# A change to a kernel

A Trainium2 kernel in Tile. Each change is traced through the code before it is run; then its result is given, and at the end why.

## The inputs

From the reference program:

~~~python
D_MODEL = 2048
BATCH = 1
SEQ = 256
DEPTH = 2
N_MIXERS = 3
D_FF = 4 * D_MODEL
NORM_EPS = 1e-6
ROPE_THETA = 500000.0
ROPE_FRACTION = 4
NEG_INF = -1e30
NSA_HEAD_DIM = 128
NSA_HEADS = D_MODEL // NSA_HEAD_DIM
NSA_KV_GROUPS = 4
NSA_CMP_BLOCK = 32
NSA_CMP_STRIDE = 16
NSA_SEL_BLOCK = 64
NSA_TOP_N = 16
NSA_WINDOW = 512
NSA_WIN_BLOCK = 128
NSA_QUERY_CHUNK = 64
NSA_FORCE_BONUS = 1e4
NSA_IN = (NSA_HEADS + 6 * NSA_KV_GROUPS) * NSA_HEAD_DIM + 3 * NSA_HEADS
GLA_HEADS = 4
GLA_KEY_DIM = D_MODEL // 2 // GLA_HEADS
GLA_VAL_DIM = D_MODEL // GLA_HEADS
GLA_GATE_RANK = 16
GLA_TAU = 16.0
GLA_CHUNK = 64
GLA_IN = GLA_HEADS * (2 * GLA_KEY_DIM + 2 * GLA_VAL_DIM) + GLA_GATE_RANK
SWA_HEAD_DIM = 64
SWA_HEADS = D_MODEL // SWA_HEAD_DIM
SWA_KV_HEADS = 4
SWA_WINDOW = 128
SWA_BLOCK = 128
SWA_IN = (SWA_HEADS + 2 * SWA_KV_HEADS) * SWA_HEAD_DIM
N_A = (DEPTH + N_MIXERS - 1) // N_MIXERS
N_B = (DEPTH + N_MIXERS - 2) // N_MIXERS
N_C = DEPTH // N_MIXERS
def setup_inputs(seed: int = 0) -> dict:
    key = jax.random.key(seed)
    keys = iter(jax.random.split(key, 32))
    def normal(shape, scale):
        return scale * jax.random.normal(next(keys), shape, jnp.float32)
    def gain(shape):
        return jnp.ones(shape, jnp.float32) + normal(shape, 0.05)
    nd = NSA_HEAD_DIM
    return {
        "x": normal((BATCH, SEQ, D_MODEL), 1.0),
        "norm_mix": gain((DEPTH, D_MODEL)),
        "norm_mlp": gain((DEPTH, D_MODEL)),
        "mlp_w_up": normal((DEPTH, D_MODEL, D_FF), D_MODEL ** -0.5),
        "mlp_w_down": normal((DEPTH, D_FF, D_MODEL), D_FF ** -0.5),
        "nsa_w_in": normal((N_A, D_MODEL, NSA_IN), D_MODEL ** -0.5),
        "nsa_w_out": normal((N_A, NSA_HEADS * nd, D_MODEL), (NSA_HEADS * nd) ** -0.5),
        "nsa_q_norm": gain((N_A, nd)),
        "nsa_k_norm": gain((N_A, 3, nd)),
        "nsa_cmp_pe": normal((N_A, 2, NSA_CMP_BLOCK, nd), 0.1),
        "nsa_cmp_w1": normal((N_A, 2, NSA_CMP_BLOCK * nd, nd), (NSA_CMP_BLOCK * nd) ** -0.5),
        "nsa_cmp_w2": normal((N_A, 2, nd, nd), nd ** -0.5),
        "gla_w_in": normal((N_B, D_MODEL, GLA_IN), D_MODEL ** -0.5),
        "gla_w_gate_up": normal((N_B, GLA_GATE_RANK, GLA_HEADS * GLA_KEY_DIM), GLA_GATE_RANK ** -0.5),
        "gla_b_gate": normal((N_B, GLA_HEADS * GLA_KEY_DIM), 0.01),
        "gla_o_norm": gain((N_B, GLA_VAL_DIM)),
        "gla_w_out": normal((N_B, GLA_HEADS * GLA_VAL_DIM, D_MODEL), (GLA_HEADS * GLA_VAL_DIM) ** -0.5),
        "swa_w_in": normal((N_C, D_MODEL, SWA_IN), D_MODEL ** -0.5),
        "swa_w_out": normal((N_C, SWA_HEADS * SWA_HEAD_DIM, D_MODEL), (SWA_HEADS * SWA_HEAD_DIM) ** -0.5),
        "swa_q_norm": gain((N_C, SWA_HEAD_DIM)),
        "swa_k_norm": gain((N_C, SWA_HEAD_DIM)),
        "swa_sinks": normal((N_C, SWA_HEADS), 0.5),
    }
def setup_inputs(seed=0):
    import zlib
    import numpy as np
    out = dict(_drawn_inputs(seed))
    spreads = {}
    factors = {'nsa_q_norm': 5.045, 'nsa_k_norm': 5.561, 'gla_b_gate': 8.0, 'gla_o_norm': 3.089}
    for name, (base, spread) in spreads.items():
        noise = np.random.default_rng([zlib.crc32(name.encode()), seed]).standard_normal(out[name].shape)
        drawn = base * np.exp(spread * noise) if base else spread * noise
        out[name] = __import__('jax').numpy.asarray(drawn.astype(out[name].dtype))
    for name, factor in factors.items():
        out[name] = (out[name] * factor).astype(out[name].dtype)
    return out
~~~

## The kernel

This version passes the check below. Parts that the changes do not touch are left out, as marked.

~~~python
import math
from contextlib import ExitStack
import numpy as np
import concourse.bass as bass
import concourse.tile as tile
from concourse import mybir
from concourse._compat import with_exitstack
F32 = mybir.dt.float32
F32R = mybir.dt.float32r
U8 = mybir.dt.uint8
AF = mybir.ActivationFunctionType
ALU = mybir.AluOpType
AX = mybir.AxisListType
P = 128
T = 256
NT = 2
D = 2048
KT = 16
NB = 4
DFF = 8192
EPS = 1e-6
NEG = -1e30
SCALE = P ** -0.5
GELU_C = math.sqrt(2.0 / math.pi)
class Plan:
    MARGIN = 250.0
    def __init__(self):
        self.t = {"pe": 0.0, "act": 0.0, "dve": 0.0, "pool": 0.0}
        self.done = {}
        self.slots = {}
        self.held = {}
        self.streams = []
    def key(self, ap):
        return ap.tensor.name
    def ready(self, *aps):
        return max([self.done.get(self.key(x), 0.0) for x in aps], default=0.0) + self.MARGIN
    def run(self, eng, cost, outs, ins):
        t = max([self.t[eng], self.t["pe"]] + [self.done.get(self.key(x), 0.0) + 60.0 for x in ins
                                               if x is not None and not isinstance(x, (int, float))])
        if eng == "pe":
            t = max([self.t["pe"]] + [self.done.get(self.key(x), 0.0) + 60.0 for x in ins])
        self.t[eng] = t + cost
        for o in outs:
            self.done[self.key(o)] = self.t[eng]
        return self.t[eng]
    def pool(self, tag, n):
        self.slots[tag] = [0.0] * n
    def can(self, needs):
        return all(sum(f <= self.t["pe"] for f in self.slots[tag]) >= n for tag, n in needs.items())
    def take(self, tag, ap):
        s = self.slots[tag]
        i = min(range(len(s)), key=lambda j: s[j])
        assert s[i] < 1e12, tag
        s[i] = 1e13
        self.held[self.key(ap)] = (tag, i)
    def give(self, ap, t=None):
        tag, i = self.held.pop(self.key(ap))
        self.slots[tag][i] = (self.t["pe"] if t is None else t) + 100.0
    def spawn(self, gen):
        s = {"gen": gen, "ready": 0.0, "need": {}, "done": False}
        self.streams.append(s)
        self._step(s)
        return s
    def _step(self, s):
        try:
            r = next(s["gen"])
            s["ready"], s["need"] = r if isinstance(r, tuple) else (r, {})
        except StopIteration:
            s["done"] = True
            self.streams.remove(s)
    def tick(self, slack=2500.0):
        taken = set()
        for s in list(self.streams):
            if max(self.t["act"], self.t["dve"]) > self.t["pe"] + slack:
                return
            if s["ready"] <= self.t["pe"]:
                if not (taken & set(s["need"])) and self.can(s["need"]):
                    self._step(s)
                else:
                    taken |= {tag for tag, n in s["need"].items() if not self.can({tag: n})}
    def drain(self, s):
        while not s["done"]:
            before = [(id(q), q["ready"], q["need"]) for q in self.streams]
            self.tick(1e9)
            if before == [(id(q), q["ready"], q["need"]) for q in self.streams]:
                self.t["pe"] += 50.0
                self.stuck = getattr(self, "stuck", 0) + 1
                assert self.stuck < 40000, [(q["gen"].__name__, q["gen"].gi_frame.f_lineno, q["ready"] - self.t["pe"], q["need"]) for q in self.streams] + [(k, v) for k, v in self.slots.items()]
    def wait(self, needs):
        while not all(sum(f < 1e12 for f in self.slots[tag]) >= n for tag, n in needs.items()):
            self.tick(1e9)
            self.t["pe"] += 50.0
            self.stuck = getattr(self, "stuck", 0) + 1
            assert self.stuck < 40000, (needs, [(q["gen"].__name__, q["gen"].gi_frame.f_lineno, q["ready"] - self.t["pe"], q["need"]) for q in self.streams] + [(k, v) for k, v in self.slots.items()])
@with_exitstack
def trunk_kernel(ctx: ExitStack, tc: tile.TileContext, a: dict, out: bass.AP):
    nc = tc.nc
    PS = bass.MemoryType.PSUM
    ctx.enter_context(tc.manual_schedule())
    W = Plan()
    uid = [0]
    def nm(s):
        uid[0] += 1
        return f"{s}_{uid[0]}"
    const = ctx.enter_context(tc.tile_pool(name="const", bufs=1))
    xpool = ctx.enter_context(tc.tile_pool(name="xpool", bufs=1))
    opool = ctx.enter_context(tc.tile_pool(name="opool", bufs=7))
    wraw = ctx.enter_context(tc.tile_pool(name="wraw", bufs=3))
    wsp = ctx.enter_context(tc.tile_pool(name="wsp", bufs=3))
    small = ctx.enter_context(tc.tile_pool(name="small", bufs=2))
    zpool = ctx.enter_context(tc.tile_pool(name="zpool", bufs=1))
    pacc = ctx.enter_context(tc.tile_pool(name="pacc", bufs=4, space=PS))
    paux = ctx.enter_context(tc.tile_pool(name="paux", bufs=4, space=PS))
    W.pool("aux", 4)
    W.pool("acc", 4)
    W.pool("op", 7)
    def free(ap):
        n = 1
        for d in ap.shape[1:]:
            n *= d
        return n
    def in_psum(ap):
        return W.key(ap).startswith("ps")
    def mm(dst, lhsT, rhs, **kw):
        n = free(rhs)
        if lhsT.dtype == F32R:
            c = n / 2.4 + 3 if n >= 128 else 107.0
        else:
            c = max(4 * n / 2.4 + 3, 214.0)
        W.run("pe", c, [dst], [lhsT, rhs])
        nc.tensor.matmul(dst, lhsT, rhs, skip_group_check=True, **kw)
    def transpose(dst, src, idn):
        W.run("pe", 56.0 if src.dtype == F32R else 110.0, [dst], [src])
        nc.tensor.transpose(dst, src, idn)
    def act(dst, src, func, bias=None, scale=None, acc=None):
        c = free(src) * 0.833 + (60 if in_psum(src) else 100)
        kw = {}
        outs = [dst]
        ins = [src]
        for k, v in (("bias", bias), ("scale", scale)):
            if v is not None:
                kw[k] = v
                if not isinstance(v, float):
                    c += 95
                    ins.append(v)
        if acc is not None:
            kw["accum_out"] = acc
            outs.append(acc)
            c += 95
        W.run("act", c, outs, ins)
        nc.scalar.activation(dst, src, func, **kw)
    def copy(dst, src):
        W.run("act", free(src) * 0.833 + (60 if in_psum(src) else 100), [dst], [src])
        nc.scalar.copy(dst, src)
    def tt(dst, x, y, op):
        W.run("dve", free(dst) * 1.042 + 75, [dst], [x, y])
        nc.vector.tensor_tensor(dst, x, y, op=op)
    def stt(dst, x, s, y, op0, op1):
        W.run("dve", free(dst) * 1.042 + 75, [dst], [x, s, y])
        nc.vector.scalar_tensor_tensor(dst, x, s, y, op0=op0, op1=op1)
    def ts(dst, x, s1, s2, op0, op1=None):
        W.run("dve", free(dst) * (1.042 if in_psum(x) else 0.53) + 100, [dst], [x, s1, s2])
        if op1 is None:
            nc.vector.tensor_scalar(dst, x, s1, None, op0=op0)
        else:
            nc.vector.tensor_scalar(dst, x, s1, s2, op0=op0, op1=op1)
    def vcopy(dst, src):
        W.run("dve", free(dst) * (1.042 if in_psum(src) else 0.53) + 75, [dst], [src])
        nc.vector.tensor_copy(dst, src)
    def reduce(dst, src, op, negate=False):
        W.run("dve", free(src) * 1.042 + 75, [dst], [src])
        nc.vector.tensor_reduce(dst, src, axis=AX.X, op=op, negate=negate)
    def recip(dst, src):
        W.run("dve", free(dst) * 8.3 + 75, [dst], [src])
        nc.vector.reciprocal(dst, src)
    def rpow(dst, src):
        W.run("pool", 2000.0, [dst], [src])
        nc.gpsimd.tensor_tensor(dst, src, mhalf[:src.shape[0], :free(src)], op=ALU.pow)
    def evac_split(hi, lo, src, scale):
        act(hi, src, AF.Copy, scale=scale)
        stt(lo, src, scale, hi.bitcast(F32), ALU.mult, ALU.subtract)
    def aux(shape, dtype=F32):
        t = paux.tile(shape, dtype, tag="aux", name=nm("psx"))
        W.take("aux", t)
        return t
    def acc():
        W.wait({"acc": 2})
        r = []
        for _ in range(NT):
            t = pacc.tile([P, 512], F32, tag="acc", name=nm("psa"))
            W.take("acc", t)
            r.append(t)
        return r
    def give(*aps):
        for x in aps:
            W.give(x, max(W.t["act"], W.t["dve"], W.t["pe"]))
    def slotted(pool, tag, n):
        W.pool(tag, n)
        def alloc(shape, dtype=F32):
            t = pool.tile(list(shape), dtype, tag=tag, name=nm(tag), bufs=n)
            W.take(tag, t)
            return t
        return alloc
    def operand():
        W.wait({"op": 1})
        t = opool.tile([P, 4, 2, T], F32R, tag="op", name=nm("op"))
        W.take("op", t)
        return t
    cid = const.tile([P, P + 4 * KT], F32, name="cid")
    nc.sync.dma_start(cid, a["cid"])
    ident = cid[:, 0:P]
    gains = cid[:, P:].rearrange("p (w k) -> p w k", k=KT)
    mhalf = const.tile([P, 8], F32, name="mhalf")
    nc.gpsimd.memset(mhalf, -0.5)
    xs = [xpool.tile([P, NT, 512], F32, name=f"xs{n}") for n in range(NB)]
    class Weights:
        AHEAD = 2
        def __init__(self, units):
            self.units = units
            self.raws = {}
            self.parts = {}
            self.loaded = 0
            self.cut = 0
            self.used = 0
        def load(self):
# ... lines 226 to 229 left out
            raw = wraw.tile([P, 2048], F32, tag="raw", name=nm("raw"))
            if m is None and i < 2:
                for h in range(2):
                    nc.sync.dma_start(raw[:, h * 1024:(h + 1) * 1024], ap[:, h * 1024:(h + 1) * 1024])
            elif m is None:
                nc.sync.dma_start(raw, ap)
            else:
                nc.sync.dma_start(raw[:, :KT * m], ap)
            self.raws[i] = raw
            self.loaded += 1
        def split(self):
            i = self.cut
            u, half = i // 2, i % 2
            if u >= len(self.units):
                return
            raw = self.raws[u]
            m = self.units[u][1]
            if m is None:
                src = raw[:, half * 1024:(half + 1) * 1024]
                hi = wsp.tile([P, 1024], F32R, tag="wh", name=nm("wh"))
                lo = wsp.tile([P, 1024], F32R, tag="wl", name=nm("wl"))
# ... lines 251 to 253 left out
            else:
                rv = raw[:, :KT * m].rearrange("p (k m) -> p k m", m=m)[:, 8 * half:8 * half + 8, :]
                w = wsp.tile([P, 8, 2, m], F32R, tag="wh", name=nm("wh"))
                copy(w[:, :, 0, :], rv)
# ... lines 258 to 260 left out
            if half == 1:
                del self.raws[u]
                self.load()
        def next(self):
            while self.cut <= self.used + self.AHEAD and self.cut < 2 * len(self.units):
                self.split()
            r = self.parts.pop(self.used)
            self.used += 1
            return r
    units = []
    for b in range(10):
        units += [(a["nsa_in"][b, kg], None) for kg in range(4)]
        if b == 3:
            units.append((a["nsa_gate"], 48))
    for half in range(2):
        units += [(a["nsa_out"][n, 2 * half + j], None) for n in range(NB) for j in range(2)]
    def mlp_units(layer):
        u = [(a["mlp_up"][layer, f], None) for f in range(8)]
        for c in range(8):
            if c < 7:
                u += [(a["mlp_up"][layer, 8 * (c + 1) + f], None) for f in range(8)]
            u += [(a["mlp_down"][layer, c, n, j], None) for n in range(NB) for j in range(2)]
        return u
    units += mlp_units(0)
    units.append((a["gla_lr"], 16))
    units += [(a["gla_in"][b, kg], None) for b in range(12) for kg in range(4)]
    units += [(a["gla_out"][n, kg], None) for n in range(NB) for kg in range(4)]
    units += mlp_units(1)
    weights = Weights(units)
    def mode_a(op, ps, kts, before=None):
        k0, k1 = kts[0], kts[-1]
        for i in range(0, len(kts), 2):
# ... lines 293 to 297 left out
            for t in range(NT):
                for j, kt in enumerate(pair):
# ... lines 300 to 303 left out
                    xl = o[:, kt % 4, 1, t * P:(t + 1) * P]
                    mm(ps[t], xh, wh, start=(kt == k0), stop=False)
                    mm(ps[t], xh, wl, start=False, stop=False)
                    mm(ps[t], xl, wh, start=False, stop=(kt == k1))
                    W.tick()
    def gate_product(m, op, before=None):
        W.wait({"aux": 1})
        ps = aux([P, 512])
        for hf in range(2):
            w = weights.next()
            for k in range(8):
                kt = 8 * hf + k
                if before is not None:
                    before(kt)
                mm(ps[:2 * m, :], w[:, k, :, :].rearrange("p a m -> p (a m)"),
                   op[kt // 4][:, kt % 4, :, :].rearrange("p a b -> p (a b)"), start=(kt == 0), stop=(kt == KT - 1))
        ga = zpool.tile([P, T], F32, tag="junk", name=nm("ga"))
        copy(ga[:2 * m, :], ps[:2 * m, 0:T])
        gz = zpool.tile([P, T], F32, tag="gz", name=nm("gz"))
# ... lines 323 to 326 left out
    def transposed(src, cols):
        pt = aux([P, 2, NT, P])
        for j, c in enumerate(cols):
            for t in range(NT):
                transpose(pt[:, j, t, :], src[:, t, c:c + P], ident)
        return pt
    class Prep:
        def __init__(self, which):
            self.which = which
            self.op = [None] * NB
            self.st = [None] * NB
            self.ss = small.tile([P, NT, NB], F32, tag="ss", name=nm("ss"))
        def start(self, n):
            self.st[n] = W.spawn(self.block(n))
        def block(self, n):
# ... lines 342 to 344 left out
            for jj in range(2):
                yield 0.0, {"aux": 1}
                pt = transposed(xs[n], [(2 * jj + j) * P for j in range(2)])
                for j in range(2):
                    k = 2 * jj + j
                    g = gains[:, self.which, 4 * n + k:4 * n + k + 1]
                    evac_split(o[:, k, 0, :], o[:, k, 1, :], pt[:, j, :, :].rearrange("p t k -> p (t k)"), g)
                give(pt)
            self.sq[n] = W.spawn(self.squares(n))
        sq = {}
        def squares(self, n):
            for t in range(NT):
                yield 0.0
                junk = zpool.tile([P, 512], F32, tag="junk", name=nm("junk"))
                act(junk, xs[n][:, t, :], AF.Square, acc=self.ss[:, t, n:n + 1])
        def before(self, kt):
            if kt % 4 == 0 and not self.st[kt // 4]["done"]:
                W.drain(self.st[kt // 4])
        def free(self):
            for o in self.op:
                W.give(o)
        def mean(self):
            for n in range(NB):
                W.drain(self.sq[n])
            ms = small.tile([P, NT], F32, tag="ms", name=nm("ms"))
            reduce(ms, self.ss, ALU.add)
            ts(ms, ms, 1.0 / D, EPS, ALU.mult, ALU.add)
            return ms
        def rstd(self):
            r = small.tile([P, NT], F32, tag="rstd", name=nm("rstd"))
            rpow(r, self.mean())
            return r
    def mlp(prep, after, last):
        op = prep.op
        with tc.tile_pool(name="mlpz", bufs=2) as zp:
            def do_up(c):
                hts = []
                for f in range(8):
                    if f % 4 == 0:
                        if c % 2:
                            ht = operand()
                        else:
                            ht = zp.tile([P, 4, 2, T], F32R, tag="ht", name=nm("ht"))
                        hts.append(ht)
                    W.wait({"aux": 1})
                    ps = aux([P, 512])
                    for half in range(2):
                        hi, lo = weights.next()
                        for j in range(8):
# ... lines 394 to 396 left out
                            o = op[kt // 4]
                            mm(ps, hi[:, j * P:(j + 1) * P], o[:, kt % 4, :, :].rearrange("p a b -> p (a b)"),
                               start=(kt == 0), stop=False)
                            mm(ps[:, T:2 * T], lo[:, j * P:(j + 1) * P], o[:, kt % 4, 0, :], start=False,
                               stop=(kt == KT - 1))
                            if j % 2:
                                W.tick()
                    zt = zp.tile([P, T], F32, tag="zt", name=nm("zt"))
                    copy(zt, ps[:, 0:T])
                    zz = zp.tile([P, T], F32, tag="zz", name=nm("zz"))
                    tt(zz, ps[:, T:2 * T], zt, ALU.add)
                    give(ps)
                    zr = zp.tile([P, T], F32, tag="zr", name=nm("zr"))
# ... lines 410 to 413 left out
            def do_down(c, hts, r2):
                for n in range(NB):
                    ps = acc()
                    mode_a(hts, ps, list(range(8)))
                    for t in range(NT):
                        stt(xs[n][:, t, :], ps[t], r2[:, t:t + 1], xs[n][:, t, :], ALU.mult, ALU.add)
                        if last and c == 7:
                            nc.sync.dma_start(out[t * P:(t + 1) * P, n * 512:(n + 1) * 512], xs[n][:, t, :])
                    give(*ps)
                    if c == 7 and after is not None:
                        after.start(n)
                if c % 2:
                    for ht in hts:
                        W.give(ht)
            cur = do_up(0)
            r2 = small.tile([P, NT], F32, tag="r2", name=nm("r2"))
            recip(r2, prep.mean())
            for c in range(8):
                nxt = do_up(c + 1) if c < 7 else None
                if c == 6:
                    prep.free()
                do_down(c, cur, r2)
                cur = nxt
    def nsa(prep, after):
        op = prep.op
        G, HPG = 4, 4
        with tc.tile_pool(name="nsa1", bufs=1) as s1, tc.tile_pool(name="nsa2", bufs=1) as s2:
            t4 = slotted(s2, "t4", 2)
            qtile = slotted(s2, "qT", 4)
            ptile = slotted(s2, "p", 2)
            pttile = slotted(s2, "pT", 2)
            rtile = slotted(s2, "rope", 1)
            cst = {}
            def constants():
                identr = s1.tile([P, P], F32R, name="identr")
                vcopy(identr, ident)
                maskf = t4([P, 288])
                nc.gpsimd.dma_start(maskf, a["nsa_mask"])
                maskr = s1.tile([P, 288], F32R, name="maskr")
                cs = zpool.tile([P, NT, 2, 32], F32, tag="gz", name="cs")
                nc.gpsimd.dma_start(cs, a["rope_tok"])
                csc = s1.tile([64, 2, 32], F32, name="csc")
                nc.gpsimd.dma_start(csc, a["rope_cmp"])
                gb = s1.tile([P, 4, 32], F32, name="gb")
                nc.gpsimd.dma_start(gb, a["nsa_g"][:, 0:32].partition_broadcast(P))
                gcol = s1.tile([P, 4], F32, name="gcol")
                nc.gpsimd.dma_start(gcol, a["nsa_gT"])
                nc.gpsimd.memset(gcol[0:32, :], 1.0)
                w2 = s1.tile([P, 2, P], F32, name="w2")
                nc.gpsimd.dma_start(w2, a["cmp_w2"])
                pe = s1.tile([P, 2, 32], F32, name="pe")
                nc.gpsimd.dma_start(pe, a["cmp_pe"])
                stack = s1.tile([96, 48], F32, name="stack")
                nc.gpsimd.dma_start(stack, a["gate_stack"])
                vsel = s1.tile([48, 2], F32, name="vsel")
                nc.gpsimd.dma_start(vsel, a["cmp_sel"])
                cst.update(identr=identr, maskr=maskr, gcol=gcol, w2=w2, pe=pe, stack=stack, vsel=vsel,
                           maskf=maskf, cs=cs, csc=csc, gb=gb)
            def tables():
# ... lines 473 to 477 left out
                for w in (0, 2, 3):
                    tb = s1.tile([P, 2, NT, 32], F32, name=f"tab{w}")
                    def bc(lo, hi):
                        return gb[:, w, lo:hi].unsqueeze(1).to_broadcast([P, NT, hi - lo])
# ... lines 482 to 486 left out
                tabc = s1.tile([64, 2, 32], F32, name="tabc")
# ... lines 488 to 491 left out
            def factors():
                rstd = prep.rstd()
                r2d = s1.tile([P, NT], F32, name="r2d")
                tt(r2d, rstd, rstd, ALU.mult)
                ts(r2d, r2d, 1.0 / P, None, ALU.mult)
                rhalf = s1.tile([P, NT], F32, name="rhalf")
                ts(rhalf, rstd, 0.5, None, ALU.mult)
                cst.update(rstd=rstd, r2d=r2d, rhalf=rhalf)
            kT = [s1.tile([P, 2, 528], F32R, name=f"kT{g}") for g in range(G)]
            vv = [s1.tile([P, 2, NT, 512], F32R, name=f"vv{i}") for i in range(2)]
            vC = s1.tile([48, G, P], F32R, name="vC")
            gt = s1.tile([P, NT, 48], F32, name="gt")
            def proj(before=None):
                ps = acc()
                mode_a(op, ps, list(range(KT)), before)
                return ps
            def normed(dst, ps):
                rstd, r2d = cst["rstd"], cst["r2d"]
                f = small.tile([P, NT, HPG], F32, tag="f", name=nm("f"))
# ... lines 511 to 514 left out
                for t in range(NT):
                    for h in range(HPG):
                        sq = zpool.tile([P, P], F32, tag="sq", name=nm("sq"), bufs=2)
# ... lines 518 to 522 left out
                f2 = small.tile([P, NT * HPG], F32, tag="f2", name=nm("f2"))
                rpow(f2, f.rearrange("p t h -> p (t h)"))
                yield W.ready(f2)
                fo = small.tile([P, NT, HPG], F32, tag="fo", name=nm("fo"))
# ... lines 527 to 532 left out
            def rope(tile_, tb):
                v = tile_.rearrange("p t (h d) -> p t h d", d=P)
                nh = v.shape[2]
                rt = rtile([P, 2, NT, nh, 32])
                ra, rb = rt[:, 0], rt[:, 1]
                def bc(w, lo, hi):
                    return tb[:, w, :, lo:hi].unsqueeze(2).to_broadcast([P, NT, nh, hi - lo])
                tt(ra, v[:, :, :, 0:32], bc(0, 0, 32), ALU.mult)
                tt(rb[:, :, :, 0:16], v[:, :, :, 16:32], bc(1, 0, 16), ALU.mult)
                tt(rb[:, :, :, 16:32], v[:, :, :, 0:16], bc(1, 16, 32), ALU.mult)
                tt(v[:, :, :, 0:32], ra, rb, ALU.add)
                W.give(rt, W.t["dve"])
# ... lines 545 to 555 left out
                        kv = kT[g0 + j][:, :, 16:528].rearrange("p a (t b k) -> p a t b k", b=2, k=P)
                        evac_split(kv[:, 0, :, br, :], kv[:, 1, :, br, :], pt[:, j, :, :],
                                   cst["gcol"][:, 2 + br:3 + br])
                    give(pt)
                W.give(kn)
            def values(ps, v):
                for t in range(NT):
                    evac_split(v[:, 0, t, :], v[:, 1, t, :], ps[t], cst["rstd"][:, t:t + 1])
                    give(ps[t])
            def compress(ps, which):
                yield 0.0, {"t4": 2}
                kc = t4([P, NT, 512])
                kcT = t4([P, G, T])
                while "rstd" not in cst:
                    yield 0.0
                for t in range(NT):
                    act(kc[:, t, :], ps[t], AF.Copy, scale=cst["rstd"][:, t:t + 1])
                    W.give(ps[t], W.t["act"])
                for gg in range(2):
                    yield W.ready(kc), {"aux": 1}
                    pt = transposed(kc, [(2 * gg + j) * P for j in range(2)])
                    vcopy(kcT[:, 2 * gg:2 * gg + 2, :], pt.rearrange("p j t k -> p j (t k)"))
                    give(pt)
                W.give(kc)
                raws = []
                for u in range(2):
                    yield 0.0, {"pT": 1}
                    raw = pttile([P, 1024])
                    nc.sync.dma_start(raw, a["cmp_w1"][which, u])
                    W.done[W.key(raw)] = W.t["pe"] + 9000.0
                    raws.append(raw)
                yield 0.0, {"aux": 1}
                ph = aux([P, 512])
                for u in range(4):
                    yield W.ready(kcT), {"qT": 1}
                    blk = qtile([P, 8, G, 16])
                    nc.gpsimd.memset(blk[:, :, :, 15:16], 0.0)
                    W.run("pool", 300.0, [blk], [])
                    for g in range(G):
                        src = kcT[:, g, 8 * u:]
                        src = bass.AP(tensor=src.tensor, offset=src.offset,
                                      ap=[list(src.ap[0]), [1, 8], [16, 15]])
                        tt(blk[:, :, g, 0:15], src,
                           cst["pe"][:, which, 8 * u:8 * u + 8].unsqueeze(2).to_broadcast([P, 8, 15]), ALU.add)
                    if u == 3:
                        W.give(kcT, W.t["dve"])
                    yield W.ready(blk, raws[u])
                    for l in range(8):
                        mm(ph[:, 0:64], raws[u][:, l * P:(l + 1) * P],
                           blk[:, l, :, :].rearrange("p g c -> p (g c)"),
                           start=(u == 0 and l == 0), stop=(u == 3 and l == 7))
                        if l == 3:
                            yield 0.0
                    W.give(blk)
                    W.give(raws[u])
                    if u < 2:
                        yield 0.0, {"pT": 1}
                        raw = pttile([P, 1024])
                        nc.sync.dma_start(raw, a["cmp_w1"][which, u + 2])
                        W.done[W.key(raw)] = W.t["pe"] + 9000.0
                        raws.append(raw)
                sq = zpool.tile([P, 64], F32, tag="gl1", name=nm("gl"))
                act(sq, ph[:, 0:64], AF.Square)
                xh = zpool.tile([P, 64], F32, tag="gl2", name=nm("gl"))
                act(xh, ph[:, 0:64], AF.Copy, scale=0.5)
                W.give(ph, W.t["act"])
                yield W.ready(xh)
                ts(sq, sq, 2 * 0.044715, 2.0, ALU.mult, ALU.add)
                tt(sq, sq, xh, ALU.mult)
                yield W.ready(sq)
                th = zpool.tile([P, 64], F32, tag="gl3", name=nm("gl"))
                act(th, sq, AF.Tanh, scale=GELU_C)
                yield W.ready(th)
                ge = zpool.tile([P, 64], F32, tag="gl4", name=nm("gl"))
                stt(ge, th, 1.0, xh, ALU.add, ALU.mult)
                w2 = cst["w2"]
                if which == 0:
                    yield W.ready(ge), {"aux": 1}
                    pk = aux([P, 512])
                    mm(pk[:64, 0:P], ge, w2[:, 0, :], start=True, stop=True)
                    sqk = zpool.tile([64, P], F32, tag="sq", name=nm("sqk"), bufs=2)
                    ssk = small.tile([64, 1], F32, tag="ssk", name=nm("ssk"))
                    act(sqk, pk[:64, 0:P], AF.Square, acc=ssk)
                    kk = s1.tile([64, P], F32, name="kk")
                    copy(kk, pk[:64, 0:P])
# ... lines 641 to 643 left out
                    rk = small.tile([64, 1], F32, tag="rk", name=nm("rk"))
# ... lines 645 to 647 left out
                    ra = zpool.tile([64, 32], F32, tag="gl1", name=nm("rca"))
                    rb = zpool.tile([64, 32], F32, tag="gl2", name=nm("rcb"))
# ... lines 650 to 661 left out
                else:
                    ge3 = zpool.tile([P, G, 3, 16], F32, tag="sq", name="ge3", bufs=2)
# ... lines 664 to 666 left out
                    for g in range(G):
                        mm(pv[:48, g * P:(g + 1) * P], ge3[:, g, :, :].rearrange("p a c -> p (a c)"),
                           w2[:, 1, :], start=True, stop=True)
                    vh = ptile([48, 512], F32R)
                    copy(vh, pv[:48, :])
                    yield W.ready(vh)
                    vl = zpool.tile([48, 512], F32, tag="junk", name="vl")
# ... lines 674 to 678 left out
            def gate():
                gz = gate_product(48, op)
                def rest():
                    yield W.ready(gz), {"aux": 1}
                    pt = aux([P, 512])
                    for t in range(NT):
                        mm(pt[:, t * 48:(t + 1) * 48], gz[:96, t * P:(t + 1) * P], cst["stack"], start=True, stop=True)
                    for t in range(NT):
                        act(gt[:, t, :], pt[:, t * 48:(t + 1) * 48], AF.Tanh, scale=cst["rhalf"][:, t:t + 1])
                    W.give(pt, W.t["act"])
                    yield W.ready(gt)
                    ts(gt, gt, 0.5, 0.5, ALU.mult, ALU.add)
                return W.spawn(rest())
            def queries(ps, g, heads):
# ... lines 693 to 697 left out
                for w in first_wait:
                    while not w["done"]:
                        yield 0.0
                yield 0.0, {"op": 1}
                oT = operand()
                oTs[g] = oT
                for hh in range(2):
                    yield W.ready(qs), {"aux": 1, "qT": 2}
                    pt = transposed(qs, [(2 * hh + j) * P for j in range(2)])
                    for j in range(2):
                        qT = qtile([P, 2, T], F32R)
                        evac_split(qT[:, 0, :], qT[:, 1, :], pt[:, j, :, :].rearrange("p t k -> p (t k)"),
                                   cst["gcol"][:, 0:1])
                        heads.append(W.spawn(attend(g, 2 * hh + j, qT, oT)))
                    give(pt)
                W.give(qs)
            def attend(g, h, qT, oT):
                k = kT[g]
                maskr = cst["maskr"]
                yield W.ready(qT, k), {"aux": 1, "p": 1}
                s0 = aux([P, 512])
                p = ptile([P, 800])
                def score(ps, lo, n, t, mask):
                    qh = qT[:, 0, t * P:(t + 1) * P]
                    ql = qT[:, 1, t * P:(t + 1) * P]
                    kh = k[:, 0, lo:lo + n]
                    kl = k[:, 1, lo:lo + n]
                    dst = ps[:, 0:n]
                    mm(dst, qh, kh, start=True, stop=False)
                    mm(dst, qh, kl, start=False, stop=False)
                    mm(ps[:, 0:mask.shape[-1]], cst["identr"], mask, start=False, stop=False)
                    mm(dst, ql, kh, start=False, stop=True)
                score(s0, 0, 272, 0, maskr[:, 0:272])
                mx = small.tile([P, 2, 2], F32, tag="mx", name=nm("mx"))
                nb0 = small.tile([P, 3], F32, tag="nb0", name=nm("nb0"))
                nb1 = small.tile([P, 3], F32, tag="nb1", name=nm("nb1"))
                sums = small.tile([P, 8], F32, tag="sums", name=nm("sums"))
                def largest(dst, src):
                    reduce(dst, src, ALU.max, negate=True)
                def ex(c0, src, nb_, br, i):
                    n = src.shape[-1]
                    act(p[:, c0:c0 + n], src, AF.Exp, bias=nb_[:, br:br + 1], scale=SCALE, acc=sums[:, i:i + 1])
# ... lines 740 to 750 left out
                score(s1b, 272, 256, 1, maskr[:, 16:272])
                W.give(qT)
                largest(nb1[:, 0:1], s1a[:, 0:16])
                largest(mx[:, 0, :], s1a[:, 16:272].rearrange("p (b k) -> p b k", b=2))
                largest(mx[:, 1, :], s1b[:, 0:256].rearrange("p (b k) -> p b k", b=2))
                tt(nb1[:, 1:3], mx[:, 0, :], mx[:, 1, :], ALU.min)
                ts(nb1, nb1, SCALE, None, ALU.mult)
                yield W.ready(nb1)
                ex(16, s1a[:, 0:16], nb1, 0, 3)
                ex(288, s1a[:, 16:144], nb1, 1, 4)
                ex(416, s1a[:, 144:272], nb1, 2, 5)
                yield 0.0
                ex(544, s1b[:, 0:128], nb1, 1, 6)
                ex(672, s1b[:, 128:256], nb1, 2, 7)
                W.give(s1a, W.t["act"])
                W.give(s1b, W.t["act"])
                yield W.ready(p)
                tt(sums[:, 4:6], sums[:, 4:6], sums[:, 6:8], ALU.add)
                wg = small.tile([P, 6], F32, tag="wg", name=nm("wg"))
                recip(wg, sums[:, 0:6])
                col = g * HPG + h
                wv = wg.rearrange("p (t b) -> p t b", b=3)
                tt(wv, wv, gt[:, :, 3 * col:3 * col + 3], ALU.mult)
                pc = p[:, 0:32].rearrange("p (t c) -> p t c", t=2)
                tt(pc, pc, wv[:, :, 0:1].to_broadcast([P, 2, 16]), ALU.mult)
                pv0 = p[:, 32:288].rearrange("p (b k) -> p b k", b=2)
                tt(pv0, pv0, wg[:, 1:3].unsqueeze(2).to_broadcast([P, 2, P]), ALU.mult)
                p3 = small.tile([P, NT, 3, 16], F32R, tag="p3", name=nm("p3"), bufs=2)
                copy(p3[:, :, 0:2, :], pc.unsqueeze(2).to_broadcast([P, NT, 2, 16]))
                yield W.ready(p3)
                pv1 = p[:, 288:800].rearrange("p (c b k) -> p c b k", b=2, k=P)
                tt(pv1, pv1, wg[:, 4:6].unsqueeze(1).unsqueeze(3).to_broadcast([P, 2, 2, P]), ALU.mult)
                tt(p3[:, :, 2, :], pc, p3[:, :, 0, :].bitcast(F32), ALU.subtract)
                yield W.ready(p, p3), {"aux": 2, "pT": 1}
                pta = aux([P, 512])
                ptb = aux([P, 512])
                ptc = ptb[:, 256:512].bitcast(F32R)
                for b in range(2):
                    transpose(pta[:, b * 256:b * 256 + P], p[:, 32 + b * P:32 + (b + 1) * P], ident)
                    transpose(pta[:, b * 256 + P:(b + 1) * 256], p[:, 288 + b * P:288 + (b + 1) * P], ident)
                for b in range(2):
                    transpose(ptb[:, b * P:(b + 1) * P], p[:, 544 + b * P:544 + (b + 1) * P], ident)
                for t in range(NT):
                    transpose(ptc[:48, t * P:(t + 1) * P], p3[:, t, :, :].rearrange("p a c -> p (a c)"),
                              cst["identr"])
                W.give(p)
                pT = pttile([P, 2, 768], F32R)
                pTc = small.tile([48, T], F32R, tag="pTc", name=nm("pTc"), bufs=2)
                copy(pT[:, 0, 0:512], pta)
                copy(pT[:, 0, 512:768], ptb[:, 0:256])
                tt(pT[:, 1, 0:512], pta, pT[:, 0, 0:512].bitcast(F32), ALU.subtract)
                W.give(pta, W.t["dve"])
                yield 0.0
                vcopy(pTc, ptb[:48, 256:512])
                tt(pT[:, 1, 512:768], ptb[:, 0:256], pT[:, 0, 512:768].bitcast(F32), ALU.subtract)
                W.give(ptb, W.t["dve"])
                yield W.ready(pT, pTc), {"aux": 1}
                po = aux([P, 512])
                v = vv[g // 2]
                for i, (br, t, lo) in enumerate(((0, 0, 0), (0, 1, 512), (1, 1, 640), (1, 0, 256))):
                    gs = slice(br * 256 + (g % 2) * P, br * 256 + (g % 2 + 1) * P)
                    n = P if t else T
                    dst = po[:, T - n:T]
                    ph_, pl_ = pT[:, 0, lo:lo + n], pT[:, 1, lo:lo + n]
                    mm(dst, v[:, 0, t, gs], ph_, start=(i == 0), stop=False)
                    mm(dst, v[:, 0, t, gs], pl_, start=False, stop=False)
                    mm(dst, v[:, 1, t, gs], ph_, start=False, stop=False)
                mm(po[:, 0:T], vC[:, g, :], pTc, start=False, stop=True)
                W.give(pT)
                copy(oT[:, h, 0, :], po[:, 0:T])
                tt(oT[:, h, 1, :], po[:, 0:T], oT[:, h, 0, :].bitcast(F32), ALU.subtract)
# ... lines 822 to 833 left out
            for i in range(2):
# ... lines 835 to 837 left out
                if i == 0:
                    first_wait.append(gate())
                for j in range(2):
                    g = 2 * i + j
                    qst.append(W.spawn(queries(proj(), g, heads[g])))
            prep.free()
            def ready(kt):
                if not qst[kt // 4]["done"]:
                    W.drain(qst[kt // 4])
                if not heads[kt // 4][kt % 4]["done"]:
                    W.drain(heads[kt // 4][kt % 4])
            for half in range(2):
# ... lines 850 to 859 left out
    def wrap(fn):
        yield 0.0
        fn()
    def gla(prep, after):
        op = prep.op
        NLEV = 8
        with tc.tile_pool(name="gla1", bufs=1) as s1, tc.tile_pool(name="gla2", bufs=1) as s2:
            g4 = slotted(s2, "g4", 6)
            g8 = slotted(s2, "g8", 2)
            kqt = slotted(s2, "kq", 2)
            atile = slotted(s2, "ath", 2)
            cum = s1.tile([P, NLEV + 1, P], F32R, name="cum")
            cumf = g8([P, NLEV + 1, P])
            nc.gpsimd.dma_start(cumf, a["gla_cum"])
            lmask = s1.tile([P, 7, 64], U8, name="lmask")
            lmaskf = zpool.tile([P, 7, 64], F32, tag="junk", name="lmaskf")
            nc.gpsimd.dma_start(lmaskf, a["gla_mask"])
            onorm = s1.tile([P, 4], F32, name="onorm")
# ... lines 878 to 882 left out
            nc.gpsimd.dma_start(bias, a["gla_b"].partition_broadcast(P))
            W.done[W.key(cumf)] = W.done[W.key(bias)] = W.t["pe"] + 12000.0
            lah = s1.tile([P, NT, 1024], F32R, name="lah")
            lal = s1.tile([P, NT, 1024], F32R, name="lal")
            cst = {}
            def consts():
                yield W.ready(cumf)
                vcopy(cum, cumf)
                W.give(cumf, W.t["dve"])
            def masks():
                vcopy(lmask, lmaskf)
# ... lines 894 to 896 left out
            def factors():
                rstd = prep.rstd()
                rq = s1.tile([P, NT], F32, name="rq")
                ts(rq, rstd, 1.0 / 16.0, None, ALU.mult)
                rhalf = s1.tile([P, NT], F32, name="rhalf2")
                ts(rhalf, rstd, 0.5, None, ALU.mult)
                cst.update(rstd=rstd, rq=rq, rhalf=rhalf)
            def decays():
# ... lines 905 to 908 left out
                for t in range(NT):
# ... lines 910 to 912 left out
                    for hf in range(2):
                        yield 0.0, {"aux": 1}
                        ps = aux([P, 512])
                        mm(ps, lr[:32, t * P:(t + 1) * P], wgu[:, hf * 512:(hf + 1) * 512], start=True, stop=True)
                        stt(z[:, hf * 512:(hf + 1) * 512], ps, rstd[:, t:t + 1],
                            bias[:, hf * 512:(hf + 1) * 512], ALU.mult, ALU.add)
# ... lines 919 to 923 left out
                    ts(z, z, 0.0, None, ALU.min)
                    zmin.append(z)
                    zexp.append(e)
                W.give(wgu)
                W.give(bias, W.t["dve"])
# ... lines 929 to 943 left out
            def proj():
                ps = acc()
                mode_a(op, ps, list(range(KT)))
                return ps
            def copy_scaled(ps, col):
                W.wait({"g4": 1})
                dst = g4((P, NT, 512))
                for t in range(NT):
                    act(dst[:, t, :], ps[t], AF.Copy, scale=col[:, t:t + 1])
                    W.give(ps[t], W.t["act"])
                return dst
            def planes(src, kq, side):
                for h in range(2):
                    yield W.ready(src), {"aux": 1}
                    pt = transposed(src, [(2 * h + cc) * P for cc in range(2)])
                    copy(kq[h][:, :, side, :], pt.rearrange("p c t k -> p c (t k)"))
                    W.give(pt, W.t["act"])
            def diagonals(q, k, dg, wait):
                for h in range(2):
                    yield W.ready(q, k)
                    for t in range(NT):
                        junk = zpool.tile([P, 512], F32, tag="junk", name=nm("dj"))
# ... lines 966 to 969 left out
                for w in wait:
                    while not w["done"]:
                        yield 0.0
                W.give(q, max(W.t["dve"], W.t["pe"]))
                W.give(k, max(W.t["dve"], W.t["pe"]))
            def attn(hd, kq, dg, wait, res):
                while not all(w["done"] for w in wait):
                    yield 0.0
                e = []
                for cc in range(2):
# ... lines 980 to 982 left out
                    for t in range(NT):
                        for hf in range(2):
# ... lines 985 to 988 left out
                            dst = pe_.rearrange("p l k -> p (l k)")
                            mm(dst, lah[:, t, c:c + P], rhs, start=True, stop=False)
                            mm(dst, lal[:, t, c:c + P], rhs, start=False, stop=True)
                            tok = slice(t * P, (t + 1) * P)
                            if l0 + 4 <= NLEV:
# ... lines 994 to 998 left out
                    for l in range(NLEV):
# ... lines 1000 to 1006 left out
                        tt(ev, ev, src, ALU.mult)
                    e.append(et)
                W.give(kq, W.t["dve"])
                att = s1.tile([P, 3, P], F32, name=nm("att")) if not shared else shared[0]
                if not shared:
                    shared.append(att)
                yield W.ready(*e), {"aux": 1}
                pc = aux([P, 512])
                for cc in range(2):
                    mm(pc[:, 0:P], e[cc][:, 0, 0:P], e[cc][:, 0, P:T], start=(cc == 0), stop=(cc == 1))
                copy(att[:, 2, :], pc[:, 0:P])
                W.give(pc, W.t["act"])
                for t in range(NT):
# ... lines 1020 to 1022 left out
                    for l in range(1, NLEV):
                        hs = 128 >> l
                        for cc in range(2):
                            tok = e[cc][:, l, t * P:(t + 1) * P]
                            right = tok.rearrange("p (b s r) -> p b s r", s=2, r=hs)[:, :, 1, :]
                            dst = pa[:, l - 1, :].rearrange("p (b r) -> p b r", r=hs)
                            mm(dst, tok, right, start=(cc == 0), stop=(cc == 1))
                    if t == NT - 1:
                        for et in e:
# ... lines 1032 to 1046 left out
            def values(ps):
                W.wait({"g4": 2})
                vh, vl = g4((P, NT, 512), F32R), g4((P, NT, 512), F32R)
                for t in range(NT):
                    evac_split(vh[:, t, :], vl[:, t, :], ps[t], cst["rstd"][:, t:t + 1])
                    give(ps[t])
                return vh, vl
            def swish(ps):
                W.wait({"g4": 1})
                sr = g4((P, NT, 512))
                for t in range(NT):
                    act(sr[:, t, :], ps[t], AF.Tanh, scale=cst["rhalf"][:, t:t + 1])
                for t in range(NT):
                    stt(sr[:, t, :], sr[:, t, :], 1.0, ps[t], ALU.add, ALU.mult)
                    W.give(ps[t], W.t["dve"])
                return sr
            def head_out(hd, wait, att, v, sr):
                while not wait["done"]:
                    yield 0.0
                ah = att[0]
# ... lines 1067 to 1070 left out
                ss = small.tile([P, NT], F32, tag="oss", name=nm("oss"))
                pos = []
                for t in range(NT):
# ... lines 1074 to 1080 left out
                    junk = zpool.tile([P, 512], F32, tag="junk", name=nm("junk"))
# ... lines 1082 to 1088 left out
                ro = small.tile([P, NT], F32, tag="ro", name=nm("ro"))
# ... lines 1090 to 1107 left out
            for pr in range(2):
# ... lines 1109 to 1117 left out
                dg = small.tile([P, 2, NT], F32, tag="dg", name=nm("dg"))
# ... lines 1119 to 1128 left out
            def ready(kt):
                if kt % 4 == 0 and not ost[kt // 4]["done"]:
                    W.drain(ost[kt // 4])
# ... lines 1132 to 1145 left out
        W.done[W.key(xs[n])] = (3000.0, 6000.0, 10000.0, 14000.0)[n]
# ... lines 1147 to 1151 left out
def _units_a(w):
    k, n = w.shape
    return w.reshape(k // 512, 4, P, n // 512, 512).transpose(3, 0, 2, 1, 4).reshape(n // 512, k // 512, P, 2048)
def _cols_b(w):
    return w.reshape(KT, P, w.shape[1]).transpose(1, 0, 2).reshape(P, -1)
def _constants():
# ... lines 1158 to 1160 left out
    def table(pos):
        ang = (pos.astype(np.float32)[:, None] * inv[None, :]).astype(np.float32)
        co, si = np.cos(ang), np.sin(ang)
        return np.stack([np.concatenate([co, co], -1), np.concatenate([-si, si], -1)], 1).astype(np.float32)
    pos = np.arange(T)
    c["rope_tok"] = table(pos).reshape(NT, P, 2, 32).transpose(1, 0, 2, 3)
    ends = np.tile(16 * np.arange(16) + 31, 4)
# ... lines 1168 to 1171 left out
    def cmp_mask(qpos):
        ok = (16 * cc + 31 <= qpos) & (cc < 15)
        ok = ok | ((cc == 15) & (qpos < 31))
        return np.where(ok, 0.0, NEG)
# ... lines 1176 to 1244 left out
def kernel(**inputs):
# ... lines 1246 to 1250 left out
    for n, v in arrays.items():
        feeds[f"in_{n}_dram"] = v
        aps[n] = nc.dram_tensor(f"in_{n}_dram", v.shape, mybir.dt.from_np(v.dtype), kind="ExternalInput").ap()
    out = nc.dram_tensor("out_0_dram", (T, D), F32, kind="ExternalOutput").ap()
# ... lines 1255 to 1259 left out
~~~

## The check

Each version is built for the chip and then run in the instruction-level simulator with its race detector on. The run must end, and the outputs must be finite and agree with the reference within bounds. A version can fail by a data race, a semaphore race, a deadlock, NaN or inf, wrong values, a read of memory that it has not written, or a refusal by the build. The simulator fills memory that was never written with NaN and refuses most reads of bytes that still belong to an earlier tile. Tile gives a tile its slot at its first write; tiles of one tag take their slots in the order in which the code first writes them, while other ready work may be reordered; a deadlock over slots is found when the kernel is built. The race detector takes semaphore waits and drains, with what follows from them, as order. Queue order serves between TensorE's matmuls and transposes, except in the row-tile case below; on another engine it does not order a compute instruction's write after an earlier compute instruction's read, whatever the distance. It also counts as data races, when nothing orders them, two engines on one PSUM bank and 32-partition quadrant, reads included; two matmuls from different row tiles of one tiling mode into one bank and quadrant; and two Pool instructions in which different Q7 cores both read or both write the same 16 partitions, the cores being counted from each operand's start partition. A wait on an engine's compute instruction covers its earlier compute instructions. Most reads of SBUF or PSUM bytes last written under another tensor's name are refused, padding included.

## Change 1, to the kernel above

~~~diff
--- before.py
+++ after.py
@@ -107,7 +107,7 @@
     opool = ctx.enter_context(tc.tile_pool(name="opool", bufs=7))
     wraw = ctx.enter_context(tc.tile_pool(name="wraw", bufs=3))
     wsp = ctx.enter_context(tc.tile_pool(name="wsp", bufs=3))
-    small = ctx.enter_context(tc.tile_pool(name="small", bufs=2))
+    small = ctx.enter_context(tc.tile_pool(name="small", bufs=3))
     zpool = ctx.enter_context(tc.tile_pool(name="zpool", bufs=1))
     pacc = ctx.enter_context(tc.tile_pool(name="pacc", bufs=4, space=PS))
     paux = ctx.enter_context(tc.tile_pool(name="paux", bufs=4, space=PS))
@@ -439,9 +439,9 @@
         G, HPG = 4, 4
         with tc.tile_pool(name="nsa1", bufs=1) as s1, tc.tile_pool(name="nsa2", bufs=1) as s2:
             t4 = slotted(s2, "t4", 2)
-            qtile = slotted(s2, "qT", 4)
-            ptile = slotted(s2, "p", 2)
-            pttile = slotted(s2, "pT", 2)
+            qtile = slotted(s2, "qT", 5)
+            ptile = slotted(s2, "p", 3)
+            pttile = slotted(s2, "pT", 1)
             rtile = slotted(s2, "rope", 1)
             cst = {}
             def constants():
@@ -577,16 +577,13 @@
                     vcopy(kcT[:, 2 * gg:2 * gg + 2, :], pt.rearrange("p j t k -> p j (t k)"))
                     give(pt)
                 W.give(kc)
-                raws = []
-                for u in range(2):
+                yield 0.0, {"aux": 1}
+                ph = aux([P, 512])
+                for u in range(4):
                     yield 0.0, {"pT": 1}
                     raw = pttile([P, 1024])
                     nc.sync.dma_start(raw, a["cmp_w1"][which, u])
-                    W.done[W.key(raw)] = W.t["pe"] + 9000.0
-                    raws.append(raw)
-                yield 0.0, {"aux": 1}
-                ph = aux([P, 512])
-                for u in range(4):
+                    W.done[W.key(raw)] = W.t["pe"] + 7000.0
                     yield W.ready(kcT), {"qT": 1}
                     blk = qtile([P, 8, G, 16])
                     nc.gpsimd.memset(blk[:, :, :, 15:16], 0.0)
@@ -599,21 +596,15 @@
                            cst["pe"][:, which, 8 * u:8 * u + 8].unsqueeze(2).to_broadcast([P, 8, 15]), ALU.add)
                     if u == 3:
                         W.give(kcT, W.t["dve"])
-                    yield W.ready(blk, raws[u])
+                    yield W.ready(blk, raw)
                     for l in range(8):
-                        mm(ph[:, 0:64], raws[u][:, l * P:(l + 1) * P],
+                        mm(ph[:, 0:64], raw[:, l * P:(l + 1) * P],
                            blk[:, l, :, :].rearrange("p g c -> p (g c)"),
                            start=(u == 0 and l == 0), stop=(u == 3 and l == 7))
                         if l == 3:
                             yield 0.0
                     W.give(blk)
-                    W.give(raws[u])
-                    if u < 2:
-                        yield 0.0, {"pT": 1}
-                        raw = pttile([P, 1024])
-                        nc.sync.dma_start(raw, a["cmp_w1"][which, u + 2])
-                        W.done[W.key(raw)] = W.t["pe"] + 9000.0
-                        raws.append(raw)
+                    W.give(raw)
                 sq = zpool.tile([P, 64], F32, tag="gl1", name=nm("gl"))
                 act(sq, ph[:, 0:64], AF.Square)
                 xh = zpool.tile([P, 64], F32, tag="gl2", name=nm("gl"))
@@ -775,7 +766,7 @@
                 tt(pc, pc, wv[:, :, 0:1].to_broadcast([P, 2, 16]), ALU.mult)
                 pv0 = p[:, 32:288].rearrange("p (b k) -> p b k", b=2)
                 tt(pv0, pv0, wg[:, 1:3].unsqueeze(2).to_broadcast([P, 2, P]), ALU.mult)
-                p3 = small.tile([P, NT, 3, 16], F32R, tag="p3", name=nm("p3"), bufs=2)
+                p3 = small.tile([P, NT, 3, 16], F32R, tag="p3", name=nm("p3"))
                 copy(p3[:, :, 0:2, :], pc.unsqueeze(2).to_broadcast([P, NT, 2, 16]))
                 yield W.ready(p3)
                 pv1 = p[:, 288:800].rearrange("p (c b k) -> p c b k", b=2, k=P)
~~~

### Trace

1. The hunks, in order.
 - `small` goes from `bufs=2` to `bufs=3`. This touches every small tag without its own `bufs`: ss, ms, rstd, r2, f, f2, fo, ssk, rk, mx, nb0, nb1, sums, wg, p3, oss, ro, dg.
 - `qT` goes 4 to 5, `p` 2 to 3, `pT` 2 to 1. These are Plan slot counts and Tile slots at once, through `slotted`.
 - In `compress`, the two-deep prefetch of `raws` becomes one load per `u`. `ph` is now taken before the first `pT` request, and the planned delay goes from 9000 to 7000.
 - In the same loop, `raws[u]` becomes `raw`, and `W.give(raw)` ends each trip.
 - `p3` drops `bufs=2`, so it has 3 slots.

2. Live small tiles. `attend` takes `p` first and then writes mx, nb0, nb1, sums, wg and p3. Could four attends hold these at once? `p` has three slots. `W.give(p)` follows the transposes of p3, which is the last of those tiles to be read. A fourth `attend` starts only after a `give`, so at most three sets are live against three slots. The larger `small` is what makes `p` = 3 consistent.

3. `pTc` keeps `bufs=2`. It is written after `pT` is taken (`pT = pttile(...)`). Its last read, `mm(po[:, 0:T], vC[:, g, :], pTc, ...)`, stands before `W.give(pT)`. With one `pT` slot only one pTc is live, so two slots suffice.

4. The `compress` loop by hand, one stream.
 - u=0: the request `{"pT": 1}` finds slot 0 free, the DMA of `a["cmp_w1"][which, 0]` is issued, a `qT` slot is taken for `blk`, eight matmuls run with `start` true at l=0, then blk and raw are given.
 - u=1: the DMA of index 1 reuses the slot. Its write must wait for the eight matmuls that read the old raw. Those are already in the program before `W.give(raw)`, so the release precedes the new first write.
 - u=3: the DMA of index 3, `W.give(kcT)`, and `stop` true at l=7.
 The indices run 0,1,2,3, as before (0,1, then u+2). Is the generator's `raw` rebound before the last read? Each trip reads `raw` and gives it before the next assignment, so it is not.

5. The removed prefetch carried no wait of its own; Tile orders DMA, matmul and reuse by tile. The change in `W.done` from 9000 to 7000 moves only the order of emission. A late DMA costs a stall on TensorE, and the matmul still waits on the transfer's semaphore.

6. The sync queue also carries the weights. Could it block on raw's slot while the freeing matmuls need a later weight? Those matmuls are emitted before the new DMA, and everything ahead of them on TensorE uses raws or splits already emitted. The waits point backwards only, so no cycle forms.

7. Two `compress` streams (which 0 and 1). Can both hold `ph` and starve each other? A stream holding `pT` asks only for `qT`. While compression runs, that pool is wanted by at most two blks out of five, provided the attends have not begun. One stream waits for `pT` holding `ph`, the other runs its eight matmuls and gives. Two of the four aux banks stay free for transposes and `pk`/`pv`. In addition, `yield 0.0, {"t4": 2}` admits the second stream only after `W.give(kcT)` at u=3 of the first.

8. `queries` waits on `for w in first_wait` before it asks for `qT`. The visible append is `first_wait.append(gate())`; whether the compress streams are in the list is in lines left out. `attend` reads `kT` columns 0:16 and `vC`, which `compress` supplies. If only timing kept those reads behind, slower compression would matter. The list's form suggests more members than the gate, but no printed line settles it.

9. Steady state with `pT` = 1. `attend` asks `{"aux": 2, "pT": 1}` while holding `p`; the `pT` holder later asks `{"aux": 1}`. Can `taken` in `tick` block the holder? If an older stream finds only one aux free, it marks aux and a younger holder is skipped. Of the busy banks, those held by attends with s1a and s1b come back: their later yields carry no needs and they give both banks. The pta/ptb holder's `yield 0.0` is likewise free of needs. So aux likely climbs to at least two, the mark on aux disappears, and the holder takes `po`.

10. What of three streams with `s0` held? Three banks out of four would be busy. If each then asked for two banks for s1a and s1b before giving s0, nothing could move; with two `p` slots it could. The give of s0 and the take of s1a/s1b are both in the left-out lines of `attend`. The visible exps for t=1 start at sums index 3, so the three for s0 come earlier, in the same gap as the release. Giving s0 first would remove the problem, but that order is unseen.

11. `qT`: `queries` asks for two, each `attend` gives its own after `score(s1b, ...)`. Five slots can leave one idle, but an attend holding `qT` needs only aux and p. Those are freed by attends further along. The cumulative `stuck` bound of 40000 is 2,000,000 planned ns. The extra serial loads add tens of thousands of ns at most.

12. Names and padding. The `pT` slot is 6144 bytes (2·768·4), and raw uses 4096 of it. `pT` columns 0:768 of both halves are written before any read: 0:512 and 512:768 for half 0 by `copy`, and the same ranges for half 1 by `tt`. Nothing stale is read from raw. For `p`, columns 0:800 are covered by the exps, those of t=1 visibly at 16:32 and 288:800, the rest in left-out lines that are unchanged.

13. Space in the `nsa` phase. `pT` −6144, `p` +3200, `qT` +2048 gives −896. The small growth is 384 for p3 plus 32 for each of the 17 other visible tags, 544, so +928. The net is +32 bytes.
 The visible sum after the change: const 800, xs 16384, operands 57344, raw weights 24576, split weights 24576, zpool 5632 (junk 2048, gz 1024, sq 1536, gl 1024), s2 36224 (t4 8192, qT 10240, p 9600, pT 6144, rope 2048), s1 about 42048, small 4832. That makes 212416 against about 212,800. It is tight, by about 400 bytes, and left-out tags could add to it.

14. Space in the `gla` phase grows by 928 with nothing given back. Visible tiles: g4 24576, kq 8192, cum 4608, lah and lal 16384, att 1536, small items about 544. The g8 and ath shapes are partly unseen, so the total cannot be formed. The `mlp` phase, with ht 16384 and z tiles 6144, is far below the limit.

15. Weighing. No printed line shows a cycle, a race or an unwritten read. The changed tile counts agree with one another: three p, three sets of small tiles, one pT over two pTc. The riskiest new access is the DMA into the single raw slot, closed by `W.give(raw)` after all eight matmuls and Tile's release wait. The remaining doubts are SBUF space, then the unseen s0 release with three attends. The forecast is a pass.

Verdict before the run: it passes the check (chance of passing: 77 in 100).

### Result

The version passed the check.

## Why change 1 passed

A near version deadlocked:

~~~text
DeadlockException: Deadlock detected!
Tile raw_273_1525 (needed by I-1526, InstDMACopy from kernel.py::235) is waiting for a slot of tag 'raw' of pool 'wraw' (bufs=3); all of that tag's slots are held by raw_228_1323, raw_234_1361, raw_242_1406.
Tile sums_266_1477 (needed by I-1497, InstActivation from kernel.py::151) is waiting for a slot of tag 'sums' of pool 'small' (bufs=2); all of that tag's slots are held by sums_254_1448, sums_260_1461.
Tile psx_275_1531 (needed by I-1536, InstMatmult from kernel.py::131) is waiting for a slot of tag 'aux' of pool 'paux' (bufs=4); all of that tag's slots are held by psx_261_1468, psx_269_1506, psx_270_1507, psx_274_1530.
[cut]
~~~

From that version to this one:

~~~diff
--- before.py
+++ after.py
@@ -108,5 +108,5 @@
     wraw = ctx.enter_context(tc.tile_pool(name="wraw", bufs=3))
     wsp = ctx.enter_context(tc.tile_pool(name="wsp", bufs=3))
-    small = ctx.enter_context(tc.tile_pool(name="small", bufs=2))
+    small = ctx.enter_context(tc.tile_pool(name="small", bufs=3))
     zpool = ctx.enter_context(tc.tile_pool(name="zpool", bufs=1))
     pacc = ctx.enter_context(tc.tile_pool(name="pacc", bufs=4, space=PS))
@@ -767,5 +767,5 @@
                 pv0 = p[:, 32:288].rearrange("p (b k) -> p b k", b=2)
                 tt(pv0, pv0, wg[:, 1:3].unsqueeze(2).to_broadcast([P, 2, P]), ALU.mult)
-                p3 = small.tile([P, NT, 3, 16], F32R, tag="p3", name=nm("p3"), bufs=2)
+                p3 = small.tile([P, NT, 3, 16], F32R, tag="p3", name=nm("p3"))
                 copy(p3[:, :, 0:2, :], pc.unsqueeze(2).to_broadcast([P, NT, 2, 16]))
                 yield W.ready(p3)
~~~

The easiest place to break was the third live `attend`. `ptile = slotted(s2, "p", 3)` lets three heads pass `{"aux": 1, "p": 1}`, and each then writes its own mx, nb0, nb1, sums, wg and p3. Plan does not count those tags; only `bufs` of `small` does.

`W.give(p)` comes after the p3 transposes, by which point the last reads of those tiles are in the program. At most three sets are therefore live, and `small` with `bufs=3`, which p3 now inherits, holds them.

The near version kept `small` at 2 with three p slots. Its message shows this: sums_266, needed by the activation I-1497, waits while sums_254 and sums_260 hold both slots. The `tt` and `recip` that finish reading a held sums tile are likely emitted after that write, so waits and queue order close a circle. The raw and psx waits are likely parts or consequences of it. The p3 limit of 2 would likely block in the same way; the message does not name it.

The kernel before change 1 had two p slots against two sets. The deciding rule is that a slot is freed only after its tile's last accessor; the message shows which tiles held the slots, and the check states that a slot is given at the first write.

On a chip. No chip run of this version is shown, and a pass in the simulator leaves that open.

The trace in hindsight. Step 2 decided it: three p slots, three sets of small tiles, released only after p3 is read. That is exactly the limit the near version's message shows being broken for sums. The byte sums of step 13 recount to 212416, about 400 under about 212,800. The pass settles that the left-out tags fit, that step 10's three s0 holders do not lock in this build, and that step 8's readers are not reached too early in the simulator. Steps 8 and 10 rested on left-out lines, as did the kq size in step 14 and the s0 columns of p in step 12. Step 11's added delay was an estimate.

To carry over. When a change raises the slots of a tile that admits concurrent generators, compare the new count with the `bufs` of every uncounted tile each generator keeps until it gives that slot back.
